# Sync queue in the expert-table stream: where the waits on the low-part splits stand relative to the u-pair reloads, in the `pre` and `main` trips

A Trainium2 kernel in raw Bass, reviewed for correctness before it was run.

## The reference

~~~python
import jax
import jax.numpy as jnp
from jax import lax
import numpy as np
D_MODEL = 1024
BATCH = 1
SEQ = 512
DEPTH = 1
D_MIX = D_MODEL
RMS_EPS = 1e-6
MLSTM_HEADS = 4
MLSTM_DQK = 128
MLSTM_DV = 128
MLSTM_CHUNK = 64
MLA_HEADS = 4
MLA_Q_RANK = 256
MLA_KV_RANK = 128
MLA_NOPE = 128
MLA_ROPE = 64
MLA_DV = 128
MLA_DQK = MLA_NOPE + MLA_ROPE
ATTN_Q_BLOCK = 128
ROPE_THETA = 10000.0
PEER_HEADS = 8
PEER_N_KEYS = 128
PEER_N_EXPERTS = PEER_N_KEYS * PEER_N_KEYS
PEER_D_KEY = 256
PEER_TOPK = 16
PEER_TOKEN_BLOCK = 128
IN_SPLITS = (
    MLSTM_HEADS * MLSTM_DQK,
    MLSTM_HEADS * MLSTM_DQK,
    MLSTM_HEADS * MLSTM_DV,
    MLSTM_HEADS * MLSTM_DV,
    MLSTM_HEADS,
    MLSTM_HEADS,
    MLA_Q_RANK,
    MLA_KV_RANK,
    MLA_ROPE,
)
D_IN = sum(IN_SPLITS)
kernel_name = 'hybrid_mlstm_mla_peer_layer'
def rms_norm(x, g):
    xf = x.astype(jnp.float32)
    y = xf * lax.rsqrt(jnp.mean(xf * xf, axis=-1, keepdims=True) + RMS_EPS)
    return (y * g.astype(jnp.float32)).astype(x.dtype)
def mlstm_group(mq, mk, mv, mo, mi, mf, b_i, b_f, norm_g):
    B, S, _ = mq.shape
    H, L = MLSTM_HEADS, MLSTM_CHUNK
    NC = S // L
    f32 = jnp.float32
    def heads(t, d):
        return t.reshape(B, S, H, d).transpose(0, 2, 1, 3).astype(f32)
    q = heads(mq, MLSTM_DQK)
    k = heads(mk, MLSTM_DQK) * (MLSTM_DQK ** -0.5)
    v = heads(mv, MLSTM_DV)
    i_pre = jnp.moveaxis((mi + b_i).astype(f32), -1, 1)
    log_f = jax.nn.log_sigmoid(jnp.moveaxis((mf + b_f).astype(f32), -1, 1))
    def to_chunks(t):
        return jnp.moveaxis(t.reshape(B, H, NC, L, *t.shape[3:]), 2, 0)
    causal = jnp.tril(jnp.ones((L, L), dtype=bool))
    def chunk_step(carry, xs):
        C, n, m = carry
        qc, kc, vc, ic, fc = xs
        b = jnp.cumsum(fc, axis=-1)
        a = b + m[..., None]
        D = b[..., :, None] - b[..., None, :] + ic[..., None, :]
        D = jnp.where(causal, D, -jnp.inf)
        m_t = jnp.maximum(a, jnp.max(D, axis=-1))
        Dw = jnp.exp(D - m_t[..., None])
        aw = jnp.exp(a - m_t)
        s = jnp.einsum('bhtd,bhsd->bhts', qc, kc) * Dw
        num = aw[..., None] * jnp.einsum('bhtd,bhde->bhte', qc, C) + jnp.einsum('bhts,bhse->bhte', s, vc)
        den = aw * jnp.einsum('bhtd,bhd->bht', qc, n) + jnp.sum(s, axis=-1)
        h = num / jnp.maximum(jnp.abs(den), jnp.exp(-m_t))[..., None]
        bL = b[..., -1]
        g = bL[..., None] - b + ic
        m_new = jnp.maximum(bL + m, jnp.max(g, axis=-1))
        decay = jnp.exp(bL + m - m_new)
        w = jnp.exp(g - m_new[..., None])
        C_new = decay[..., None, None] * C + jnp.einsum('bhs,bhsd,bhse->bhde', w, kc, vc)
        n_new = decay[..., None] * n + jnp.einsum('bhs,bhsd->bhd', w, kc)
        return (C_new, n_new, m_new), h
    init = (jnp.zeros((B, H, MLSTM_DQK, MLSTM_DV), f32),
            jnp.zeros((B, H, MLSTM_DQK), f32),
            jnp.zeros((B, H), f32))
    xs = (to_chunks(q), to_chunks(k), to_chunks(v), to_chunks(i_pre), to_chunks(log_f))
    _, h = lax.scan(chunk_step, init, xs)
    h = jnp.moveaxis(h, 0, 2).reshape(B, H, S, MLSTM_DV).transpose(0, 2, 1, 3)
    h = rms_norm(h, norm_g.reshape(H, MLSTM_DV)).reshape(B, S, H * MLSTM_DV)
    return (jax.nn.sigmoid(mo.astype(f32)) * h).astype(mq.dtype)
def apply_rope(t, cos, sin):
    nope, rp = t[..., :MLA_NOPE], t[..., MLA_NOPE:]
    half = MLA_ROPE // 2
    r1, r2 = rp[..., :half], rp[..., half:]
    rot = jnp.concatenate([r1 * cos - r2 * sin, r1 * sin + r2 * cos], axis=-1)
    return jnp.concatenate([nope, rot], axis=-1)
def mla_group(cq, ckv, kr, positions, cq_g, w_uq, ckv_g, w_ukv, q_g, k_g):
    B, S, _ = cq.shape
    H = MLA_HEADS
    f32 = jnp.float32
    q = (rms_norm(cq, cq_g) @ w_uq).reshape(B, S, H, MLA_DQK)
    kv = (rms_norm(ckv, ckv_g) @ w_ukv).reshape(B, S, H, MLA_NOPE + MLA_DV)
    k_nope, v = kv[..., :MLA_NOPE], kv[..., MLA_NOPE:]
    k_rope = jnp.broadcast_to(kr[:, :, None, :], (B, S, H, MLA_ROPE))
    k = jnp.concatenate([k_nope, k_rope], axis=-1)
    q = rms_norm(q, q_g)
    k = rms_norm(k, k_g)
    inv_freq = ROPE_THETA ** (-jnp.arange(0, MLA_ROPE, 2, dtype=f32) / MLA_ROPE)
    ang = positions.astype(f32)[..., None] * inv_freq
    cos = jnp.cos(ang)[:, :, None, :].astype(q.dtype)
    sin = jnp.sin(ang)[:, :, None, :].astype(q.dtype)
    q = apply_rope(q, cos, sin).transpose(0, 2, 1, 3)
    k = apply_rope(k, cos, sin).transpose(0, 2, 1, 3)
    v = v.transpose(0, 2, 1, 3)
    QB = ATTN_Q_BLOCK
    NB = S // QB
    scale = MLA_DQK ** -0.5
    key_pos = jnp.arange(S)
    def attend(args):
        q_blk, bi = args
        sc = jnp.einsum('bhqd,bhkd->bhqk', q_blk, k).astype(f32) * scale
        q_pos = bi * QB + jnp.arange(QB)
        sc = jnp.where(key_pos[None, :] <= q_pos[:, None], sc, -jnp.inf)
        p = jax.nn.softmax(sc, axis=-1).astype(v.dtype)
        return jnp.einsum('bhqk,bhkd->bhqd', p, v)
    q_blocks = jnp.moveaxis(q.reshape(B, H, NB, QB, MLA_DQK), 2, 0)
    o = lax.map(attend, (q_blocks, jnp.arange(NB)))
    o = jnp.moveaxis(o, 0, 2).reshape(B, H, S, MLA_DV).transpose(0, 2, 1, 3)
    return o.reshape(B, S, H * MLA_DV)
def peer(h, w_q, keys_1, keys_2, u_table, v_table):
    B, S, D = h.shape
    T = B * S
    TB = PEER_TOKEN_BLOCK
    K = PEER_TOPK
    half = PEER_D_KEY // 2
    def block(xb):
        qry = (xb @ w_q).reshape(TB, PEER_HEADS, PEER_D_KEY)
        s1 = jnp.einsum('thd,nd->thn', qry[..., :half], keys_1)
        s2 = jnp.einsum('thd,nd->thn', qry[..., half:], keys_2)
        v1, i1 = lax.top_k(s1, K)
        v2, i2 = lax.top_k(s2, K)
        cand = (v1[..., :, None] + v2[..., None, :]).reshape(TB, PEER_HEADS, K * K)
        sc, ci = lax.top_k(cand, K)
        idx = (jnp.take_along_axis(i1, ci // K, axis=-1) * PEER_N_KEYS
               + jnp.take_along_axis(i2, ci % K, axis=-1))
        gate = jax.nn.softmax(sc.astype(jnp.float32), axis=-1)
        act = jax.nn.gelu(jnp.einsum('thed,td->the', u_table[idx], xb).astype(jnp.float32), approximate=False)
        return jnp.einsum('the,thed->td', (gate * act).astype(xb.dtype), v_table[idx])
    y = lax.map(block, h.reshape(T // TB, TB, D))
    return y.reshape(B, S, D).astype(h.dtype)
def setup_inputs(seed: int = 0) -> dict:
    key = jax.random.key(seed)
    ks = jax.random.split(key, 24)
    f32 = jnp.float32
    def normal(k, shape, scale):
        return jax.random.normal(k, shape, f32) * scale
    def gain(k, shape):
        return 1.0 + 0.02 * jax.random.normal(k, shape, f32)
    x = jax.random.normal(ks[0], (BATCH, SEQ, D_MODEL), f32)
    offsets = jax.random.randint(ks[1], (BATCH, 1), 0, 1024, dtype=jnp.int32)
    positions = (offsets + jnp.arange(SEQ, dtype=jnp.int32)[None, :]).astype(jnp.int32)
    return {
        'x': x,
        'positions': positions,
        'attn_norm_g': gain(ks[2], (DEPTH, D_MODEL)),
        'w_in': normal(ks[3], (DEPTH, D_MODEL, D_IN), D_MODEL ** -0.5),
        'b_igate': normal(ks[4], (DEPTH, MLSTM_HEADS), 0.1),
        'b_fgate': jnp.linspace(3.0, 6.0, MLSTM_HEADS, dtype=f32)[None, :] + normal(ks[5], (DEPTH, MLSTM_HEADS), 0.1),
        'mlstm_norm_g': gain(ks[6], (DEPTH, MLSTM_HEADS * MLSTM_DV)),
        'cq_norm_g': gain(ks[7], (DEPTH, MLA_Q_RANK)),
        'w_uq': normal(ks[8], (DEPTH, MLA_Q_RANK, MLA_HEADS * MLA_DQK), MLA_Q_RANK ** -0.5),
        'ckv_norm_g': gain(ks[9], (DEPTH, MLA_KV_RANK)),
        'w_ukv': normal(ks[10], (DEPTH, MLA_KV_RANK, MLA_HEADS * (MLA_NOPE + MLA_DV)), MLA_KV_RANK ** -0.5),
        'q_norm_g': gain(ks[11], (DEPTH, MLA_DQK)),
        'k_norm_g': gain(ks[12], (DEPTH, MLA_DQK)),
        'w_out': normal(ks[13], (DEPTH, D_MIX, D_MODEL), D_MIX ** -0.5),
        'ffn_norm_g': gain(ks[14], (DEPTH, D_MODEL)),
        'peer_w_q': normal(ks[15], (DEPTH, D_MODEL, PEER_HEADS * PEER_D_KEY), D_MODEL ** -0.5),
        'peer_keys_1': normal(ks[16], (DEPTH, PEER_N_KEYS, PEER_D_KEY // 2), (PEER_D_KEY // 2) ** -0.5),
        'peer_keys_2': normal(ks[17], (DEPTH, PEER_N_KEYS, PEER_D_KEY // 2), (PEER_D_KEY // 2) ** -0.5),
        'peer_u': normal(ks[18], (DEPTH, PEER_N_EXPERTS, D_MODEL), D_MODEL ** -0.5),
        'peer_v': normal(ks[19], (DEPTH, PEER_N_EXPERTS, D_MODEL), PEER_HEADS ** -0.5),
    }
def reference(x, positions, attn_norm_g, w_in, b_igate, b_fgate, mlstm_norm_g, cq_norm_g, w_uq,
              ckv_norm_g, w_ukv, q_norm_g, k_norm_g, w_out, ffn_norm_g, peer_w_q, peer_keys_1,
              peer_keys_2, peer_u, peer_v):
    split_idx = [int(s) for s in np.cumsum(IN_SPLITS)[:-1]]
    for l in range(DEPTH):
        h = rms_norm(x, attn_norm_g[l])
        proj = h @ w_in[l]
        mq, mk, mv, mo, mi, mf, cq, ckv, kr = jnp.split(proj, split_idx, axis=-1)
        y_m = mlstm_group(mq, mk, mv, mo, mi, mf, b_igate[l], b_fgate[l], mlstm_norm_g[l])
        y_a = mla_group(cq, ckv, kr, positions, cq_norm_g[l], w_uq[l], ckv_norm_g[l], w_ukv[l],
                        q_norm_g[l], k_norm_g[l])
        mixed = jnp.concatenate([y_m.astype(x.dtype), y_a.astype(x.dtype)], axis=-1)
        x = x + mixed @ w_out[l]
        h = rms_norm(x, ffn_norm_g[l])
        x = x + peer(h, peer_w_q[l], peer_keys_1[l], peer_keys_2[l], peer_u[l], peer_v[l])
    return x
_drawn_inputs = setup_inputs
def setup_inputs(seed=0):
    import zlib
    import numpy as np
    out = dict(_drawn_inputs(seed))
    spreads = {}
    factors = {'b_igate': 64.0,
     'mlstm_norm_g': 26.317,
     'cq_norm_g': 6.922,
     'ckv_norm_g': 5.536,
     'q_norm_g': 6.882,
     'k_norm_g': 6.886,
     'ffn_norm_g': 8.0}
    for name, (base, spread) in spreads.items():
        noise = np.random.default_rng([zlib.crc32(name.encode()), seed]).standard_normal(out[name].shape)
        drawn = base * np.exp(spread * noise) if base else spread * noise
        out[name] = jnp.asarray(drawn.astype(out[name].dtype))
    for name, factor in factors.items():
        out[name] = (out[name] * factor).astype(out[name].dtype)
    return out
~~~

## The kernel before

This version passed the check below.

Parts that the change does not touch are left out, as marked.

~~~python
import itertools
from contextlib import ExitStack
import concourse.bass as bass
import numpy as np
from concourse import mybir
F32 = mybir.dt.float32
F32R = mybir.dt.float32r
I32 = mybir.dt.int32
U32 = mybir.dt.uint32
ALU = mybir.AluOpType
ACT = mybir.ActivationFunctionType
AX_X = mybir.AxisListType.X
P = 128
D = 1024
S = 512
TB = S // P
KD = D // P
H = 4
DH = 128
ROPE = 64
HALF = ROPE // 2
DQK = DH + ROPE
QR, KVR = 256, 128
D_IN = 4 * H * DH + 2 * H + QR + KVR + ROPE
COL_G = 4 * H * DH
NW = D_IN - COL_G
N_Q = 2 * H
N_KV = N_Q + QR
N_KR = N_KV + KVR
UNIT = 2 * DH
UNITS = COL_G // UNIT
EPS = 1e-6
PH = 8
NK = 128
TOPK = 16
NEG = -1e30
LOWEST = -3.0e38
TWO_PI = 2.0 * np.pi
MAGIC = 1.5 * 2.0**23
RUNS = []
# ... lines 41 to 49 left out
CAND = _pos
C_ID, C_IOTA, C_MIN, C_NEG, C_FREQ, C_GQ, C_GK = 0, 128, 256, 384, 512, 544, 736
C_OFF = 928
C_W = 960
PACK = float(2**15)
V_ATT, V_ML, V_CQ, V_CKV, V_BI, V_BF = 0, 8, 12, 14, 15, 16
V_W = 17
E_BLOCKS = NK
GROUP = 4
PAIR = 2 * GROUP
V_RING = 8
GROUPS = E_BLOCKS // GROUP
KEPT = 3
SAVED = E_BLOCKS - KEPT * GROUP
ND = S - P
NE = 32
NA = ND - NE
T1 = P + NE
SLOTS = PH * TOPK
CHUNK = 32
CHUNKS = NA // CHUNK
BATCH = 4
BATCHES = NA // BATCH
PRE_BODY, PRE_TRIPS = 4, 18
MAIN_BODY, MAIN_TRIPS = 8, 6
OH_RING = 4
RING = 4
MAIN_BATCHES = 16
PER_BLOCK = 3 * KD
PER_BATCH = MAIN_BODY * PER_BLOCK // MAIN_BATCHES
BATCHES_IN = [(2 * j, 2 * j + 1) for j in range(MAIN_BODY)]
PRE = PRE_BODY * PRE_TRIPS
POST = PRE + MAIN_BODY * MAIN_TRIPS
POOL_FIRST, SHARE_FROM = 16, 20
Z_BANKS = 2
POST_ADDS = 1
LEAD = 3
assert E_BLOCKS - POST == 2 * RING and PRE_BODY == RING and MAIN_BODY % RING == 0
assert MAIN_BATCHES * MAIN_TRIPS >= BATCHES > MAIN_BATCHES * (MAIN_TRIPS - 1) and MAIN_BATCHES * BATCH == 2 * CHUNK
EXP_TRIP, TRI_TRIP = PRE_TRIPS - 3, PRE_TRIPS - 2
NORM_AT, TAB_AT = 62, 68
SHARED = list(range(SHARE_FROM, POST, 2))
DOTS = [""] * POST + ["aa"] * 4 + [""] * 4
for _n in range(POST):
    if _n + 2 in SHARED:
        DOTS[_n] = "aa"
for _n in [*range(PRE - 25, PRE, 2), *range(PRE + 1, PRE + 32, 2), PRE + 4, PRE + 14, PRE + 24]:
    DOTS[_n] += "b"
for _n in [*range(PRE - 14, PRE, 4), *range(PRE + 32, POST)]:
    DOTS[_n] += "a"
U_DOTS = SLOTS + NE
GATHERS = 2 * U_DOTS
for _n in range(POST + 4, E_BLOCKS):
    DOTS[_n] = "w" * POST_ADDS
ALL_DOTS = "".join(DOTS)
# ... lines 105 to 107 left out
ORDER = [(kind, ALL_DOTS[:x].count(kind)) for x, kind in enumerate(ALL_DOTS)]
def dots_before(n):
    return len("".join(DOTS[:n]))
DOTS_PRE = dots_before(PRE)
GELU_TRIP = 4
ADDS_LEFT = GATHERS - dots_before(E_BLOCKS)
ADD_GROUPS = GROUPS - 2
def adds_of(g):
    return g * ADDS_LEFT // ADD_GROUPS - (g - 1) * ADDS_LEFT // ADD_GROUPS if g <= ADD_GROUPS else 0
assert "b" not in "".join(DOTS[PRE + GELU_TRIP * MAIN_BODY:])
PIECE_SIZE = 1800
CHOOSE_SIZES = (400, 2400, 1000, 3100, 1000, 1900, 600, 3350, 3350, 3350, 3350, 200, 400, 700)
Y_BANKS = (4, 5, 6, 7, 2, 3, 0, 1)
LAG_T, LAG_V = 2, 4
# ... lines 122 to 162 left out
JOBS = front_jobs()
INDEX = {name: n for n, (name, _) in enumerate(JOBS)}
ENGINE_OF = dict(JOBS)
NTH = {name: sum(e == eng for _, e in JOBS[: n + 1]) for n, (name, eng) in enumerate(JOBS)}
D_OFF = [0, 512, 896, 1152]
D_ALL = 1280
MID = 11
WO_AT = 5
LAST_OF_UNIT = [(n, h) for n in ("mq", "mk") for h in (1, 3)] + [(n, i, TB - 1) for n in ("mv", "mo") for i in (0, 1)]
def build(nc, a):
    ctx = ExitStack()
    with ctx:
# ... lines 175 to 177 left out
        def sem(name):
            return ctx.enter_context(nc.semaphore(name))
        fence = ctx.enter_context(nc.sbuf_tensor("whole_sbuf", [P, (212800 // 4)], F32))
        ps = ctx.enter_context(nc.psum_tensor("banks", [P, 8, 512], F32))
# ... lines 182 to 288 left out
        ROW_KB = {kb: at(f"rows_{kb}", kb, [P, D]) for kb in (110, 114, 195, 199, 38, 42, 46, 50, 162, 118, 122, 126, 130, 34, 177)}
        WIDE, MAIN, POST_KB, LATE = (110, 114, 195, 199, 38, 42, 46, 50), (110, 114, 195, 199), (162, 110, 114), (118, 122, 126, 130, 34, 177)
        U_WIDE = DOTS_PRE // len(WIDE) * len(WIDE)
        POST_TURNS = 3
        U_LATE = U_DOTS + POST_TURNS * len(POST_KB)
        U_SLOT = [WIDE[s % len(WIDE)] if s < U_WIDE else MAIN[s % len(MAIN)] if s < U_DOTS
                  else POST_KB[(s - U_DOTS) % len(POST_KB)] if s < U_LATE
                  else (LATE + POST_KB)[(s - U_LATE) % (len(POST_KB) + len(LATE))] for s in range(len(ORDER))]
        U_ROWS = len(WIDE)
        U_NTH = [U_SLOT[:s].count(U_SLOT[s]) for s in range(len(ORDER))]
        U_BEFORE = [max([x for x in range(s) if U_SLOT[x] == U_SLOT[s]], default=None) for s in range(len(ORDER))]
        V_KB = (62, 66, 38, 42, 46, 50, 54, 58)
# ... lines 301 to 308 left out
        w32 = at("w32", 197, [P, GROUP, NA])
        w_hi = [at(f"w_hi{q}", kb, [P, GROUP, NA], F32R) for q, kb in enumerate((186, 166))]
        w_lo = [at(f"w_lo{q}", kb, [P, GROUP, NA], F32R) for q, kb in enumerate((191.5, 171.5))]
        yT = at("yT", 86, [P, KD, ND])
        h2_first = ps[:, 2:4, :].rearrange("p b d -> p (b d)")
        act_d = nc.dram_tensor("act_scratch", [GROUPS, P, GROUP, NA], F32).ap()
        h2x_d = nc.dram_tensor("h2x_scratch", [NE, D], F32).ap()
        gate_d = nc.dram_tensor("gate_scratch", [NK // PAIR, P, CHUNKS, PAIR, CHUNK], F32).ap()
        consts_in = sem("consts_in")
        x_in = [sem(f"x_in{t}") for t in range(TB)]
        c_in = sem("c_in")
        wi_in = [sem(f"wi_in{i}") for i in range(3)]
        chi_ready = sem("chi_ready")
        clo_ready = sem("clo_ready")
        wihi_ready = sem("wihi_ready")
        wihi_half = sem("wihi_half")
        wilo_ready = sem("wilo_ready")
        hhi_ready = sem("hhi_ready")
        keys_in = sem("keys_in")
        pos_in = sem("pos_in")
        wsmall_in = sem("wsmall_in")
        wout_in = sem("wout_in")
        wohi_ready = sem("wohi_ready")
        wolo_ready = sem("wolo_ready")
        mixhi_ready = sem("mixhi_ready")
        gain_in = sem("gain_in")
        wq_in = [sem(f"wq_in{i}") for i in range(3)]
        wqhi_ready = sem("wqhi_ready")
        wqlo_ready = sem("wqlo_ready")
        bank_done = sem("bank_done")
        freed = {"A": sem("bank_freed_scalar"), "D": sem("bank_freed_vector")}
        dve_step = sem("dve_step")
        one_ready = sem("one_ready")
        x_sq = sem("x_sq")
        exp_ready = sem("exp_ready")
        var_ready = sem("var_ready")
        root_ready = sem("root_ready")
        vecs_in = sem("vecs_in")
        xT_in = [sem(f"xT_in{k}") for k in range(KD)]
        hlo_ready = sem("hlo_ready")
        rr_ready = sem("rr_ready")
        mqk_scaled = sem("mqk_scaled")
        fabs_ready = sem("fabs_ready")
        ln_ready = sem("ln_ready")
        m_ready = sem("m_ready")
        em_ready = sem("em_ready")
        c_sq = sem("c_sq")
        c_ready = sem("c_ready")
        kr_ready = sem("kr_ready")
        qk_sq = sem("qk_sq")
        ang_ready = sem("ang_ready")
        trig_ready = sem("trig_ready")
        ones_ready = sem("ones_ready")
        dpre_ready = sem("dpre_ready")
        dexp_ready = sem("dexp_ready")
        den_ready = sem("den_ready")
        h_scaled = sem("h_scaled")
        h_sq_ready = sem("h_sq_ready")
        h_root = sem("h_root")
        h_normed = sem("h_normed")
        qk_ready = sem("qk_ready")
        pad_ready = sem("pad_ready")
        rowmax_ready = sem("rowmax_ready")
        mixed_ready = sem("mixed_ready")
        x2_ready = sem("x2_ready")
        x2_sq = sem("x2_sq")
        h2_ready = sem("h2_ready")
        h2hi_ready = sem("h2hi_ready")
        h2lo_ready = sem("h2lo_ready")
        gate_pre = sem("gate_pre")
        gate_exp = sem("gate_exp")
        tri_ready = sem("tri_ready")
        triT_done = sem("triT_done")
        u_in = [sem(f"u_in{m}") for m in range(2)]
        uhi_ready = sem("uhi_ready")
        ulo_pool = sem("ulo_pool")
        ulo_dve = sem("ulo_dve")
        z_done = sem("z_done")
        act_ready = sem("act_ready")
        act_saved = [sem(f"act_saved{i}") for i in range(RING)]
        oh_ready = sem("oh_ready")
        oh_square = sem("oh_square")
        oh_scalar = sem("oh_scalar")
        tab_ready = sem("tab_ready")
        gate_done = sem("gate_done")
        gate_staged = sem("gate_staged")
        gate_saved = [sem(f"gate_saved{i}") for i in range(2)]
        v_in = [sem(f"v_in{m}") for m in range(V_RING // 2)]
        actg_in = [sem(f"actg_in{i}") for i in range(2)]
        gates_in = sem("gates_in")
        pairs_in = [sem(f"gate_pairs_in{m}") for m in range(2)]
        vhi_ready = sem("vhi_ready")
        vlo_ready = sem("vlo_ready")
        w_ready = sem("w_ready")
        whi_ready = sem("whi_ready")
        wlo_ready = sem("wlo_ready")
        y_done = sem("y_done")
        v_done = sem("v_done")
        y_added = sem("y_added")
        idx_ready = sem("idx_ready")
        ug_in = {kb: sem(f"rows_in_{kb}") for kb in ROW_KB}
        g1_in = sem("g1_in")
        yT_ready = sem("yT_ready")
        yT_turned = sem("yT_turned")
        dot_done = sem("dot_done")
        h2_placed = sem("h2_placed")
        h2x_saved = sem("h2x_saved")
        h2x_in = sem("h2x_in")
        idx1_ready = sem("idx1_ready")
        idx1_in = sem("idx1_in")
        z1_ready = sem("z1_ready")
        share_open = sem("share_open")
        z0_ready = sem("z0_ready")
        out_saved = sem("out_saved")
        def bank(job):
            return ps[:, INDEX[job] % 8, :]
        def arrived(eng, job):
            eng.wait_ge(bank_done, INDEX[job] + 1)
        def emptied(eng, job):
            eng.wait_ge(freed[ENGINE_OF[job]], NTH[job])
        def free(ins, job):
            ins.then_inc(freed[ENGINE_OF[job]], 1)
        def gate_bank(b):
            return ps[:, 4 + b % 4, :].rearrange("p (w n) -> p w n", w=BATCH)
        def lo_slot(n):
            return n % 4 if n < POST else n % 2
        def wait_ulo(eng, i, base, body):
            if isinstance(i, int):
                n = i * body + base
                if n < POOL_FIRST:
                    eng.wait_ge(ulo_pool, n + 1)
                elif n < SHARE_FROM:
                    eng.wait_ge(ulo_dve, n + 1 - POOL_FIRST)
                elif n in SHARED:
                    eng.wait_ge(ulo_pool, POOL_FIRST + SHARED.index(n) + 1)
                else:
                    eng.wait_ge(ulo_dve, n + 1 - POOL_FIRST - sum(m < n for m in SHARED))
            elif base % 2 == 0:
                eng.wait_ge(ulo_pool, i * (body // 2) + (POOL_FIRST + (base - SHARE_FROM) // 2 + 1))
            else:
                eng.wait_ge(ulo_dve, i * (body // 2) + (SHARE_FROM - POOL_FIRST + (base - SHARE_FROM - 1) // 2 + 1))
        def staged_at(b):
            chunk, t0 = divmod(b * BATCH, CHUNK)
            return stage[chunk][:, :, t0:t0 + BATCH]
        block = ctx.enter_context(nc.Block())
        @block.sync
        def _(sp):
            w_v = a["w_in"].rearrange("(k p) n -> p k n", p=P)
            def load_unit(r):
                if r >= 3:
                    sp.wait_ge(wilo_ready, r - 2)
                sp.dma_start(wi_raw[:, r % 3, :, :], w_v[:, :, r * UNIT:(r + 1) * UNIT]).then_inc(wi_in[r % 3], 16)
            load_unit(0)
            sp.dma_start(vecs[:, 0:V_W], a["vecs"]).then_inc(vecs_in, 16)
            for k in range(KD):
                sp.dma_start(xT[:, k, :], a["xT"][:, k, :]).then_inc(xT_in[k], 16)
            sp.dma_start(c_raw[:], w_v[:, :, COL_G:D_IN]).then_inc(c_in, 16)
            sp.dma_start(consts[:], a["consts"]).then_inc(consts_in, 16)
            sp.dma_start(sel[:], a["head_rows"]).then_inc(consts_in, 16)
            for t in range(TB):
                sp.dma_start(x_res[:, t, :], a["x"][t * P:(t + 1) * P, :]).then_inc(x_in[t], 16)
            load_unit(1)
            load_unit(2)
            sp.dma_start(keysT[:], a["keysT"]).then_inc(keys_in, 16)
            arrived(sp, ("c", TB - 1))
            sp.dma_start(w_uq[:], a["w_uq"].rearrange("(k p) n -> p k n", p=P)).then_inc(wsmall_in, 16)
            sp.dma_start(w_ukv[:], a["w_ukv"]).then_inc(wsmall_in, 16)
            sp.dma_start(pos_i[:], a["positions"]).then_inc(pos_in, 16)
            for r in range(3, UNITS):
                load_unit(r)
            arrived(sp, ("S", H - 1, TB - 1))
            sp.dma_start(w_out[:], a["w_out"].rearrange("(k p) n -> p k n", p=P)).then_inc(wout_in, 16)
            arrived(sp, ("pv", *attention_units()[-1]))
            sp.dma_start(ffn_gain[:], a["ffn_gain"]).then_inc(gain_in, 16)
            wq_v = a["w_q"].rearrange("(k p) n -> p k n", p=P)
            for h in range(PH):
                if h == 1:
                    sp.wait_ge(mixed_ready, 1)
                if h == 2:
                    arrived(sp, ("out", TB - 1, 1))
                if h >= 3:
                    sp.wait_ge(wqlo_ready, h - 2)
                sp.dma_start(wq_raw[h % 3][:], wq_v[:, :, h * UNIT:(h + 1) * UNIT]).then_inc(wq_in[h % 3], 16)
                if h == 1:
                    sp.wait_ge(h2_ready, 2)
                    sp.dma_start(h2x_d, h2_nat[0:NE, H2_SLOT[1], :]).then_inc(h2x_saved, 16)
            def load_u(pair, m):
                sp.dma_start(u_raw[:, 2 * m:2 * m + 2, :, :].rearrange("p n k e -> p (n k e)"),
                             a["uT"][bass.ds(pair, 1)].rearrange("o p n k e -> (o p) (n k e)")).then_inc(u_in[m], 16)
            sp.wait_ge(wqlo_ready, PH)
            arrived(sp, ("qry", PH - 2, 1))
            for m in range(2):
                load_u(m, m)
            def save_act(n, j, g):
                sp.wait_ge(act_ready, n + 1)
                sp.dma_start(act_d[bass.ds(g, 1), :, j % GROUP, :].rearrange("o p t -> (o p) t"),
                             act_out[:, j % RING, :]).then_inc(act_saved[j % RING], 16)
            def pre(i):
                for j in range(PRE_BODY):
                    n = i * PRE_BODY + j
                    wait_ulo(sp, i, j, PRE_BODY)
                    if j % 2:
                        load_u(i * (PRE_BODY // 2) + (j + 3) // 2, j // 2)
                    if not (isinstance(n, int) and n < 2):
                        save_act(n - 2, j + 2, i * (PRE_BODY // GROUP) + (j - 2) // GROUP)
            for i in range(SHARE_FROM // PRE_BODY):
                pre(i)
                if i == 0:
                    sp.wait_ge(h2_placed, 1)
                    sp.wait_ge(h2x_saved, 16)
                    for x in range(P // NE):
                        sp.dma_start(h2x[x * NE:(x + 1) * NE, :], h2x_d).then_inc(h2x_in, 16)
            with sp.Fori(SHARE_FROM // PRE_BODY, PRE_TRIPS) as i:
                pre(i)
            def save_gates(i, chunk):
                sp.wait_ge(gate_staged, i * MAIN_BATCHES + (chunk + 1) * CHUNK // BATCH)
                sp.dma_start(gate_d[:, :, bass.ds(i * 2 + chunk, 1)].rearrange("g p o n t -> p g (o n t)"),
                             stage[chunk][:].rearrange("p (g n) t -> p g (n t)", n=PAIR)).then_inc(gate_saved[chunk], 16)
            def main(i, last=False):
                for j in range(MAIN_BODY):
                    n = i * MAIN_BODY + (PRE + j)
                    wait_ulo(sp, i, PRE + j, MAIN_BODY)
                    if j % 2:
                        load_u(i * (MAIN_BODY // 2) + (PRE + j + 3) // 2, j % 4 // 2)
                    if not isinstance(n, int) or n - 2 < SAVED:
                        save_act(n - 2, j + 2, i * (MAIN_BODY // GROUP) + (PRE + j - 2) // GROUP)
                    if j == MAIN_BODY // 2 + 1 and not last:
                        save_gates(i, 0)
                    if j == 1 and not (isinstance(i, int) and i == 0):
                        save_gates(i - 1, 1)
            sp.wait_ge(tri_ready, 2 * (TB - 1) + 1)
            for y in range(P // NE):
                sp.dma_start(g1[y * NE:(y + 1) * NE, :], tri[0:NE, 0, 0, y * NE:(y + 1) * NE]).then_inc(g1_in, 16)
            main(0)
            with sp.Fori(1, MAIN_TRIPS - 1) as i:
                main(i)
            main(MAIN_TRIPS - 1, last=True)
            def load_v(pair, m):
                sp.dma_start(v_pairs[m][:].rearrange("p n d -> p (n d)"),
                             a["v_pairs"][bass.ds(pair, 1)].rearrange("o p n d -> (o p) (n d)")).then_inc(v_in[m], 16)
            def load_act(g, q):
                sp.dma_start(act_in[q][:], act_d[bass.ds(g, 1)].rearrange("o p n t -> (o p) n t")
                             ).then_inc(actg_in[q], 16)
            def load_pair(pair, m):
                sp.dma_start(gate_pairs[m][:].rearrange("p c n t -> p (c n t)"),
                             gate_d[bass.ds(pair, 1)].rearrange("o p c n t -> (o p) (c n t)")
                             ).then_inc(pairs_in[m], 16)
            def half_pair(pair, half):
                return gate_d[pair, :, :, half * GROUP:(half + 1) * GROUP, :].rearrange("p c n t -> p c (n t)")
            def post_load_u(n):
                wait_ulo(sp, 0, n, 1)
                wait_ulo(sp, 0, n + 1, 1)
                load_u((n + 4) // 2, n % 4 // 2)
            save_gates(MAIN_TRIPS - 1, 0)
            post_load_u(POST)
            sp.wait_ge(z_done, POST)
            load_v(SAVED // 2, 0)
            post_load_u(POST + 2)
            for q in range(RING):
                sp.wait_ge(act_saved[q], 16 * SAVED // RING)
            sp.wait_ge(gate_saved[1], 16 * (CHUNKS // 2))
            sp.wait_ge(gate_saved[0], 16 * (CHUNKS + 1) // 2)
            sp.dma_start(gates[:].rearrange("p c n t -> p c (n t)"), half_pair(SAVED // PAIR, 1)).then_inc(gates_in, 16)
            load_v(SAVED // 2 + 1, 1)
            load_pair(NK // PAIR - 1, 0)
            load_v(SAVED // 2 + 2, 2)
            sp.wait_ge(z_done, E_BLOCKS)
            load_v(SAVED // 2 + 3, 3)
            def second(p, r, pair):
                if not isinstance(p, int) or p + 2 < GROUPS:
                    sp.wait_ge(w_ready, p + 1)
                    if not isinstance(p, int) or p + 2 >= KEPT:
                        load_act(p + (2 - KEPT), r % 2)
                if r % 2 == 0:
                    if not isinstance(p, int) or p + 4 < GROUPS:
                        load_pair(pair, (r // 2 + 1) % 2)
                    elif p + 3 < GROUPS:
                        m = (r // 2 + 1) % 2
                        sp.dma_start(gate_pairs[m][:, :, 0:GROUP, :].rearrange("p c n t -> p c (n t)"),
                                     half_pair(SAVED // PAIR, 0)).then_inc(pairs_in[m], 16)
                for j in range(0, GROUP, 2):
                    b = p * GROUP + (j + V_RING)
                    if isinstance(p, int) and b >= E_BLOCKS:
                        continue
                    sp.wait_ge(v_done, p * GROUP + (j + 2))
                    n = p * 2 + (j + V_RING) // 2
                    n = n + SAVED // 2 if isinstance(p, int) and b < E_BLOCKS - SAVED else n + (SAVED - E_BLOCKS) // 2
                    load_v(n, r % 2 * 2 + j // 2)
            for p in range(4):
                second(p, p, p // 2)
            with sp.Fori(1, GROUPS // 4 - 1) as i:
                for r in range(4):
                    second(i * 4 + r, r, i * 2 + r // 2)
            for p in range(GROUPS - 4, GROUPS):
                second(p, p % 4, p // 2)
            sp.wait_ge(dot_done, GATHERS)
            sp.dma_start(a["out"][0:P, :], x_res[:, 0, :]).then_inc(out_saved, 16)
            for o in range(6):
                half, t = o // 3, 1 + o % 3
                ds = slice(half * 512, (half + 1) * 512)
                sp.wait_ge(y_added, o + 1)
                sp.dma_start(a["out"][t * P:(t + 1) * P, ds], x_res[:, t, ds]).then_inc(out_saved, 16)
            sp.wait_ge(out_saved, 16 * 7)
        @block.gpsimd
        def _(pool):
            def split_unit(r):
                pool.wait_ge(wihi_ready, r + 1)
                if r == 0:
                    pool.wait_ge(wihi_half, 1)
                nc.gpsimd.tensor_tensor(wi_lo[:, r % 2, :, :], wi_raw[:, r % 3, :, :],
                                        wi_hi[:, r % 2, :, :].bitcast(F32), ALU.subtract).then_inc(wilo_ready, 1)
            nc.gpsimd.memset(ones_sq[:], 1.0).then_inc(rr_ready, 1)
            def scale_heads(rows, last):
                emptied(pool, ("rr",))
                emptied(pool, last)
                nc.gpsimd.tensor_tensor(rows[:], rows[:], r_row[:].unsqueeze(1).to_broadcast([P, H, S]), ALU.mult
                                        ).then_inc(mqk_scaled, 1)
            for r in range(6):
                split_unit(r)
                if r == 3:
                    scale_heads(mqT, ("mq", H - 1))
            scale_heads(mkT, ("mk", H - 1))
            pool.wait_ge(kr_ready, 1)
            nc.gpsimd.memset(v_aug[:, :, :, DH:DH + 1], 1.0).then_inc(ones_ready, 1)
            for r in range(6, UNITS):
                split_unit(r)
            def over_width(ap):
                u = ap.rearrange("p (t h) -> p t h", h=H).unsqueeze(3)
                return u.to_broadcast([P, TB, H, DH])
            num = numall[:, :, :, 0:DH]
            arrived(pool, ("mo", 1, TB - 1))
            for x in (1, 3):
                nc.gpsimd.memset(qkT[ROPE:P, x, :, :], 0.0).then_inc(pad_ready, 1)
            pool.wait_ge(pad_ready, 2)
            emptied(pool, ("num", H - 1, 1))
            pool.wait_ge(den_ready, 1)
            nc.gpsimd.tensor_tensor(num, num, over_width(stat[:, 13, 0:16]), ALU.mult).then_inc(h_scaled, 1)
            pool.wait_ge(h_scaled, 1)
            nc.gpsimd.tensor_tensor(h_sq[:], num, num, ALU.mult).then_inc(h_sq_ready, 1)
            def split_out(k):
                pool.wait_ge(wohi_ready, k + 1)
                nc.gpsimd.tensor_tensor(wo_lo[:, k, :], w_out[:, k, :], wo_hi[k].bitcast(F32),
                                        ALU.subtract).then_inc(wolo_ready, 1)
            for k in range(KD // 2):
                split_out(k)
            pool.wait_ge(h_root, 1)
            nc.gpsimd.tensor_tensor(num, num, over_width(stat[:, 7, 0:16]), ALU.mult).then_inc(h_normed, 1)
            pool.wait_ge(h_normed, 1)
            nc.gpsimd.tensor_tensor(mixed[:, :, 0:H * DH].rearrange("p t (h d) -> p t h d", h=H), num,
                                    og[:].rearrange("p t (h d) -> p t h d", h=H), ALU.mult).then_inc(mixed_ready, 1)
            for k in range(KD // 2, KD):
                split_out(k)
            for h in range(PH):
                pool.wait_ge(wqhi_ready, h + 1)
                nc.gpsimd.tensor_tensor(wq_lo[h % 2][:], wq_raw[h % 3][:], wq_hi[h % 2][:].bitcast(F32),
                                        ALU.subtract).then_inc(wqlo_ready, 1)
            def split_u(n):
                pool.wait_ge(uhi_ready, n + 1)
                if n == 3:
                    arrived(pool, ("qry", PH - 1, 1))
                nc.gpsimd.tensor_tensor(u_lo[:, n % 4, :, :], u_raw[:, n % 4, :, :],
                                        u_hi[:, n % 4, :, :].bitcast(F32), ALU.subtract).then_inc(ulo_pool, 1)
            v_flat = a["v"].rearrange("n p d -> (n p) d")
            def gather_u(s):
                if U_BEFORE[s] is not None:
                    pool.wait_ge(dot_done, U_BEFORE[s] + 1)
                kind, x = ORDER[s]
                if kind == "b" and x == 0:
                    pool.wait_ge(idx1_ready, 1)
                    for y in range(P // NE):
                        nc.gpsimd.dma_start(idx1[y * NE:(y + 1) * NE, :], idx1n[0:NE, y * NE:(y + 1) * NE]
                                            ).then_inc(idx1_in, 16)
                    pool.wait_ge(idx1_in, 16 * (P // NE))
                if s == U_DOTS:
                    pool.wait_ge(gate_saved[1], 16 * (CHUNKS // 2))
                if s == U_LATE:
                    pool.wait_ge(z_done, E_BLOCKS)
                at_x = idx0[:, x:x + 1] if kind in "av" else idx1[:, x:x + 1]
                nc.gpsimd.indirect_dma_start(
                    ROW_KB[U_SLOT[s]][:], None, a["u"] if kind in "ab" else v_flat,
                    bass.IndirectOffsetOnAxis(ap=at_x, axis=0)).then_inc(ug_in[U_SLOT[s]], 16)
            for n in range(POOL_FIRST):
                split_u(n)
            pool.wait_ge(idx_ready, 1)
            s = 0
            for n in range(len(DOTS)):
                while s < len(ORDER) and (U_BEFORE[s] is None or U_BEFORE[s] < dots_before(n)):
                    gather_u(s)
                    s += 1
                if n + 2 in SHARED:
                    pool.wait_ge(share_open, SHARED.index(n + 2) + 1)
                    split_u(n + 2)
            while s < len(ORDER):
                gather_u(s)
                s += 1
        @block.scalar
        def _(act):
            roots = [0]
            def root(cols):
                roots[0] += 1
                act.wait_ge(var_ready, roots[0])
                nc.scalar.activation(cols, cols, ACT.Sqrt).then_inc(root_ready, 1)
            def copy(out, src):
                return nc.scalar.activation(out, src, ACT.Copy)
            def round_unit(r):
                act.wait_ge(wi_in[r % 3], r // 3 * 16 + 16)
                if r >= 2:
                    arrived(act, LAST_OF_UNIT[r - 2])
                copy(wi_hi[:, r % 2, :, :], wi_raw[:, r % 3, :, :]).then_inc(wihi_ready, 1)
            act.wait_ge(one_ready, 1)
            nc.scalar.activation(stat[:, 15, 31:32], stat[:, 15, 31:32], ACT.Sqrt)
            act.wait_ge(wi_in[0], 16)
            copy(wi_hi[:, 0, 0:KD // 2, :], wi_raw[:, 0, 0:KD // 2, :]).then_inc(wihi_ready, 1)
            act.wait_ge(vecs_in, 16)
            for k in range(KD):
                act.wait_ge(xT_in[k], 16)
                nc.scalar.activation(hT_hi[:, k, :], xT[:, k, :], ACT.Copy,
                                     scale=vecs[:, V_ATT + k:V_ATT + k + 1]).then_inc(hhi_ready, 1)
            for t in range(TB):
                act.wait_ge(x_in[t], 16)
                nc.scalar.activation(x_junk[:], x_res[:, t, :], ACT.Square,
                                     accum_out=stat[:, 0, t:t + 1]).then_inc(x_sq, 1)
                act.wait_ge(x_sq, t + 1)
            root(stat[:, 1, 0:TB])
# ... lines 733 to 906 left out
            def trip(i, exp_after=None):
                for j in range(PRE_BODY):
                    n = i * PRE_BODY + j
                    round_u(n + LEAD, j + LEAD, isinstance(n, int) and n + LEAD < RING)
                    gelu(n, j, isinstance(i, int) and i == 0)
# ... lines 912 to 918 left out
            with act.Fori(EXP_TRIP + 1, PRE_TRIPS) as i:
                trip(i)
            round_u(PRE + LEAD, LEAD)
            act.wait_ge(dot_done, U_WIDE)
            def take_gates(i, b, first):
# ... lines 924 to 940 left out
            def main(i, first=False, last=False):
                for j in range(MAIN_BODY):
                    n = i * MAIN_BODY + (PRE + j)
                    if not last or i * MAIN_BATCHES + 2 * j < BATCHES:
                        take_gates(i, 2 * j, first)
# ... lines 946 to 951 left out
                    if isinstance(i, int) and i == GELU_TRIP and j == 2:
                        act.wait_ge(dot_done, dots_before(PRE + GELU_TRIP * MAIN_BODY))
                        nc.scalar.activation(z1[:], z1[:], ACT.Gelu).then_inc(z1_ready, 1)
            main(0, True)
# ... lines 956 to 994 left out
        def _(dve):
# ... lines 996 to 1405 left out
            sizes = itertools.cycle(CHOOSE_SIZES)
            for n in range(POOL_FIRST - 2, PRE):
                while done < (n - POOL_FIRST + 3) * PIECE_SIZE:
                    done += next(sizes)
# ... lines 1410 to 1435 left out
            for i in range(MAIN_TRIPS):
                for j in range(MAIN_BODY):
                    splits_and_dots(PRE + i * MAIN_BODY + j)
                    for n in range(2):
                        if i * MAIN_BATCHES + 2 * j + 2 + n < BATCHES:
# ... lines 1441 to 1518 left out
        def _(pe):
# ... lines 1520 to 1754 left out
            for n in range(SHARE_FROM):
                if n < Z_BANKS:
                    emptied(pe, JOBS[(len(JOBS) - 1) // 8 * 8 + n][0])
                first_product(n, n, 0, n, 1, first=n < Z_BANKS)
            with pe.Fori(SHARE_FROM // PRE_BODY, TRI_TRIP) as i:
                for j in range(PRE_BODY):
                    first_product(i * PRE_BODY + j, j, i, j, PRE_BODY)
            for n in range(TRI_TRIP * PRE_BODY, PRE):
                if n == (TRI_TRIP + 1) * PRE_BODY - 2:
                    pe.wait_ge(tri_ready, 2 * (TB - 1) + 1)
                    for t in range(TB - 1):
# ... lines 1766 to 1780 left out
            def main(i, first=False, last=False):
                for j in range(MAIN_BODY):
                    between = [((b + 1) * PER_BATCH - 1 - j * PER_BLOCK,
                                lambda b=b: gate_matrices(i, b, first and b < 4))
                               for b in BATCHES_IN[j] if not last or i * MAIN_BATCHES + b < BATCHES]
                    first_product(i * MAIN_BODY + (PRE + j), j, i, PRE + j, MAIN_BODY, between=between)
            main(0, True)
            with pe.Fori(1, MAIN_TRIPS - 1) as i:
# ... lines 1789 to 1842 left out
def kernel(x, positions, attn_norm_g, w_in, b_igate, b_fgate, mlstm_norm_g, cq_norm_g, w_uq, ckv_norm_g,
# ... lines 1844 to 1892 left out
    aps = {k: nc.dram_tensor("in_" + k, v.shape, mybir.dt.from_np(v.dtype), kind="ExternalInput").ap()
           for k, v in arrays.items()}
    aps["out"] = nc.dram_tensor("y", (S, D), mybir.dt.float32, kind="ExternalOutput").ap()
# ... lines 1896 to 1899 left out
~~~

## The change

The sync engine streams expert blocks two at a time into the four-slot `u_raw` ring, and issues a reload only on odd steps. The change moves `wait_ulo` into the branch that issues the reload, so the queue waits once per pair instead of once per block. Even steps can then go straight to saving the activation block, guarded by `act_ready`. The aim is fewer sequencer waits and earlier activation saves in both the `pre` and the `main` trips.

~~~diff
--- before.py
+++ after.py
@@ -505,10 +505,10 @@
                              act_out[:, j % RING, :]).then_inc(act_saved[j % RING], 16)
             def pre(i):
                 for j in range(PRE_BODY):
                     n = i * PRE_BODY + j
-                    wait_ulo(sp, i, j, PRE_BODY)
                     if j % 2:
+                        wait_ulo(sp, i, j, PRE_BODY)
                         load_u(i * (PRE_BODY // 2) + (j + 3) // 2, j // 2)
                     if not (isinstance(n, int) and n < 2):
                         save_act(n - 2, j + 2, i * (PRE_BODY // GROUP) + (j - 2) // GROUP)
             for i in range(SHARE_FROM // PRE_BODY):
@@ -526,10 +526,10 @@
                              stage[chunk][:].rearrange("p (g n) t -> p g (n t)", n=PAIR)).then_inc(gate_saved[chunk], 16)
             def main(i, last=False):
                 for j in range(MAIN_BODY):
                     n = i * MAIN_BODY + (PRE + j)
-                    wait_ulo(sp, i, PRE + j, MAIN_BODY)
                     if j % 2:
+                        wait_ulo(sp, i, PRE + j, MAIN_BODY)
                         load_u(i * (MAIN_BODY // 2) + (PRE + j + 3) // 2, j % 4 // 2)
                     if not isinstance(n, int) or n - 2 < SAVED:
                         save_act(n - 2, j + 2, i * (MAIN_BODY // GROUP) + (PRE + j - 2) // GROUP)
                     if j == MAIN_BODY // 2 + 1 and not last:
~~~

## The check

The check is the build for the chip, then a run in the instruction-level simulator with its race detector on. The run must end, and the outputs must be finite and agree with the reference within bounds. The ways it can end:

A. it passes
B. a data race: two accesses to the same memory (SBUF, PSUM or DRAM) that nothing orders, a PSUM bank conflict among them
C. a semaphore race: a wait that different increments can meet, or an increment or clear that is not ordered with a wait and can change what the wait sees
D. deadlock or hang: instructions wait on each other for ever, whether the build finds the cycle, the simulator stops, or the run times out
E. NaN or inf turns up in an output or on the way
F. wrong values: finite, but they differ from the reference by more than the check allows
G. a read of memory that was never written or still holds another tile's data, or an access out of bounds
H. the build refuses the kernel: no space, an operand or instruction that the hardware rules do not allow, or a check of the builder such as low-precision accumulation
I. the chip stops the program with an error

## The review, before the run

**u_raw ring, the highest risk.** On odd step n, `load_u` loads the pair (n+3)//2 into `u_raw[:, 2 * m:2 * m + 2, :, :]`. Those slots hold blocks n-1 and n. Each block has two readers: the scalar engine's rounding into `u_hi`, and the split that computes `u_raw - u_hi` into `u_lo`. The reload must come after both splits.

The engine that splits a block depends on n, as `wait_ulo` shows:
- n < 16: both blocks of a pair are split on GpSimd. The odd wait is `ulo_pool >= n + 1`, and the increments come in block order, so it covers n-1. Safe.
- n = 16..19: both are on Vector, with `ulo_dve >= n - 15`. Safe for the same reason.
- n >= 20, n < POST = 120: `SHARED` is every even block. Even blocks are split on GpSimd (`ulo_pool`), odd ones on Vector (`ulo_dve`). The odd wait says nothing about the even block.

First case: `Fori` trip i = 5, j = 1, n = 21. The remaining wait is `ulo_dve >= 2*5 - 5 = 5`, which is the split of block 21. The load is pair 12, blocks 24 and 25, into slots 0 and 1. Slot 0 holds block 20, which GpSimd reads in `split_u(20)` and signals with `ulo_pool` reaching 17. The last `ulo_pool` value sync waits for is now 16, at n = 15. The removed even wait was the one asking for 17. The same gap recurs at odd n = 21..71 and 73..119, 50 reloads in all.

**Is there another path from `split_u(n-1)` to this DMA?**
- Through Scalar: Vector's split of n needs `uhi_ready`. Rounding runs `LEAD` = 3 ahead of gelu, so it can know products only up to about n-4. Not enough.
- Through `save_act`: the even step before waits `act_ready >= n - 2`, so block n-3 is finished. Block n-1 is not covered. The odd step's own save stands after the load.
- Through the gathers: Vector's dots wait for rows that GpSimd gathers. Dots up to step n-3 use rows whose slots were freed 8 (later 4) dots earlier. Those gathers are issued before `split_u(n-1)` in the GpSimd stream, so they prove nothing about it.
- `share_open` and `dot_done` are waits made by GpSimd, so they order it after others and not the reverse.
- An explicit wait on `ulo_pool` in the omitted Vector code could close the gap. Nothing shown suggests one, since Vector does not need GpSimd's low part.

The engines run independent streams ordered only by semaphores (the Trainium skill, "Trainium Architecture — The Big Picture"). The DMA write to slot (n-1)%4 and the GpSimd read of it are therefore unordered. `post_load_u` confirms the contract: it waits for both `n` and `n + 1` before reloading.

**Checked and found safe.**
- `u_in[m]` counts: reload n needs the split of n, hence Scalar's rounding, hence the earlier load of that slot pair. Two loads never share the semaphore in flight.
- `save_act` on even steps still waits `act_ready`, which is what protects `act_out`.
- Wait arithmetic: for n = 73 the integer form gives 73+1-16-27 = 31, and the `Fori` form gives 4+26+1 = 31.
- Tail: `post_load_u(120)` waits on blocks 120 and 121, both Vector. `load_v` waits `z_done >= POST`.
- No deadlock: waits were only removed.
- Shapes, dtypes, space and initial writes are untouched.

**Numerics.** If the reload landed first, `split_u` would subtract block n-1's high part from block n+3's raw data. That would be badly wrong, yet finite. GpSimd usually finishes while Vector does its two dots, so values may well survive. The race detector, looking at ordering, should report first.

The place that deserves the least trust is the odd-only `wait_ulo(sp, i, j, PRE_BODY)` in `pre` once i reaches 5, and its twin in `main`.

Chances: A 10%, B 85%, C 1%, D 1%, E 0.5%, F 1.5%, G 0.5%, H 0.3%, I 0.2%.

Forecast: B

## The result

The version failed with a data race.

~~~text
RaceCondition: Single-core race (core 0)
WRITE(u_raw_121) without proper synchronization with prior op READ(u_raw_121) which is Pool instruction #64, but this WRITE is only synchronized with Pool instructions through #55. The current op is SDMA packets on HWDGE queue of SP (qSPDynamicHW) engines 0,1,2,3,4,5,6,7,8,9,10,11,12,13,14,15 (#74 on engine 0).
Prior Instruction I-956 :  PL TensorTensor wait:S[uhi_ready]>=21 out=[dt.float32r@u_lo_123_set:[[4096, 128], [1, 1024]]] in=[dt.float32@u_raw_121_set:[[4096, 128], [1, 1024]], dt.float32@u_hi_122_set:[[4096, 128], [1, 1024]]] op=AluOpType.subtract  update:S[ulo_pool]++1
Current Instruction I-356 :  SP DMACopy out=[dt.float32@u_raw_121_set:[[4096, 128], [1, 2048]], R64[SP_bcreg0_lo:SP_bcreg0_hi]] in=[dt.float32@in_uT_set:R[SP_tmp_354][[2048, 128], [1, 2048]], R64[SP_bcreg0_lo:SP_bcreg0_hi]] queue=qSPDynamicHW mode=Copy oob_is_err=True cce_op=AluOpType.bypass single_packet=False ant_dge_precooked=True  update:S[u_in0]+=16
~~~

## The repair

A later version passed the same check. Against the failing version:

~~~diff
--- before.py
+++ after.py
@@ -500,53 +500,53 @@
             for m in range(2):
                 load_u(m, m)
             def save_act(n, j, g):
                 sp.wait_ge(act_ready, n + 1)
                 sp.dma_start(act_d[bass.ds(g, 1), :, j % GROUP, :].rearrange("o p t -> (o p) t"),
                              act_out[:, j % RING, :]).then_inc(act_saved[j % RING], 16)
             def pre(i):
                 for j in range(PRE_BODY):
                     n = i * PRE_BODY + j
+                    wait_ulo(sp, i, j, PRE_BODY)
                     if j % 2:
-                        wait_ulo(sp, i, j, PRE_BODY)
                         load_u(i * (PRE_BODY // 2) + (j + 3) // 2, j // 2)
                     if not (isinstance(n, int) and n < 2):
                         save_act(n - 2, j + 2, i * (PRE_BODY // GROUP) + (j - 2) // GROUP)
             for i in range(SHARE_FROM // PRE_BODY):
                 pre(i)
                 if i == 0:
                     sp.wait_ge(h2_placed, 1)
                     sp.wait_ge(h2x_saved, 16)
                     for x in range(P // NE):
                         sp.dma_start(h2x[x * NE:(x + 1) * NE, :], h2x_d).then_inc(h2x_in, 16)
-            with sp.Fori(SHARE_FROM // PRE_BODY, PRE_TRIPS) as i:
+            for i in range(SHARE_FROM // PRE_BODY, PRE_TRIPS):
                 pre(i)
             def save_gates(i, chunk):
                 sp.wait_ge(gate_staged, i * MAIN_BATCHES + (chunk + 1) * CHUNK // BATCH)
                 sp.dma_start(gate_d[:, :, bass.ds(i * 2 + chunk, 1)].rearrange("g p o n t -> p g (o n t)"),
                              stage[chunk][:].rearrange("p (g n) t -> p g (n t)", n=PAIR)).then_inc(gate_saved[chunk], 16)
             def main(i, last=False):
                 for j in range(MAIN_BODY):
                     n = i * MAIN_BODY + (PRE + j)
+                    wait_ulo(sp, i, PRE + j, MAIN_BODY)
                     if j % 2:
-                        wait_ulo(sp, i, PRE + j, MAIN_BODY)
                         load_u(i * (MAIN_BODY // 2) + (PRE + j + 3) // 2, j % 4 // 2)
                     if not isinstance(n, int) or n - 2 < SAVED:
                         save_act(n - 2, j + 2, i * (MAIN_BODY // GROUP) + (PRE + j - 2) // GROUP)
                     if j == MAIN_BODY // 2 + 1 and not last:
                         save_gates(i, 0)
                     if j == 1 and not (isinstance(i, int) and i == 0):
                         save_gates(i - 1, 1)
             sp.wait_ge(tri_ready, 2 * (TB - 1) + 1)
             for y in range(P // NE):
                 sp.dma_start(g1[y * NE:(y + 1) * NE, :], tri[0:NE, 0, 0, y * NE:(y + 1) * NE]).then_inc(g1_in, 16)
             main(0)
-            with sp.Fori(1, MAIN_TRIPS - 1) as i:
+            for i in range(1, MAIN_TRIPS - 1):
                 main(i)
             main(MAIN_TRIPS - 1, last=True)
             def load_v(pair, m):
                 sp.dma_start(v_pairs[m][:].rearrange("p n d -> p (n d)"),
                              a["v_pairs"][bass.ds(pair, 1)].rearrange("o p n d -> (o p) (n d)")).then_inc(v_in[m], 16)
             def load_act(g, q):
                 sp.dma_start(act_in[q][:], act_d[bass.ds(g, 1)].rearrange("o p n t -> (o p) n t")
                              ).then_inc(actg_in[q], 16)
             def load_pair(pair, m):
~~~

## Which parts matter

Each of these was run through the same check:

- the repair without its part at lines 521 to 521 (from `with sp.Fori(SHARE_FROM // PRE_BODY, PRE_TRIPS) as i:`) of the failing version: passed the check
- the repair without its part at lines 543 to 543 (from `with sp.Fori(1, MAIN_TRIPS - 1) as i:`) of the failing version: passed the check
- only the part of the repair at lines 509 to 510 (from `if j % 2:`) of the failing version: failed with a data race, as before
- only the part of the repair at lines 521 to 521 (from `with sp.Fori(SHARE_FROM // PRE_BODY, PRE_TRIPS) as i:`) of the failing version: failed with a data race, as before
- only the part of the repair at lines 530 to 531 (from `if j % 2:`) of the failing version: failed with a data race, as before
- only the part of the repair at lines 543 to 543 (from `with sp.Fori(1, MAIN_TRIPS - 1) as i:`) of the failing version: failed with a data race, as before

## Why

**The fault.** In `pre` and `main` the call to `wait_ulo` now stands under `if j % 2:`, so the sync queue waits only for the split of an odd block before it reloads the pair. The reload writes two slots of `u_raw`, those of blocks n-1 and n. One wait is enough while both blocks are split on the same engine, because then the later increment implies the earlier one. From block `SHARE_FROM` = 20 to `POST` - 1 = 119 that no longer holds. Even blocks are in `SHARED`, are split by GpSimd and count in `ulo_pool`. Odd blocks count in `ulo_dve`. The odd wait therefore leaves the even split unordered.

**How the message comes about.**
- The reader waits `S[uhi_ready]>=21`. `split_u` waits for `n + 1`, so this is `split_u(20)`, which reads slot 0.
- The writer covers 2048 elements per partition, which is two slots, and updates `u_in0`, so m = 0. The first reload of slot 0 after that read is at trip i = 5, j = 1, n = 21. It brings pair 5*2 + (1+3)//2 = 12, blocks 24 and 25.
- Before it, sync waits `ulo_dve` >= 5*2 + (4 - 10 + 1) = 5, which is block 21. The dropped wait for block 20 was `ulo_pool` >= 5*2 + (16 - 10 + 1) = 17.
- The last `ulo_pool` value sync had waited for is 16, at n = 15. In the printed GpSimd code, `split_u(15)` is followed by the first eight gathers, one for each row buffer of `WIDE`, and then by `split_u(20)`. That is nine instructions on, and 64 - 55 = 9. "Only synchronized with Pool instructions through #55" thus fits `split_u(15)`, if the tool does not number the waits between the two. No path had carried knowledge of `split_u(20)` to the sync queue.

**What removes it.** Moving `wait_ulo` back in front of `if j % 2:` does, and it is needed in both functions. Only lines 509 to 510 restored still raced, and so did only lines 530 to 531. With `pre` repaired, the expected next case is n = 73: block 72 needs `ulo_pool` >= 43, while the last wait, for block 70, asked for 42. The text of that failure is not shown, so this is counted from the code.

This is a cure and not a silencing. The restored wait is on the increment that the split itself posts, so the DMA cannot be issued before GpSimd has finished reading.

**What has nothing to do with it.** The two changes from `sp.Fori` to Python `range` play no part. Each alone still raced, and the repair passed without the first and also without the second. The kernel before the change has both waits in place and both `Fori` loops, and it passed. The smallest repair among those run is therefore the two moved waits, which is the code of the kernel before.

**Not settled.** The message shows one pair of accesses. The other 49 odd reloads from n = 23 to n = 119 are expected from the same arithmetic, but the message names only the first, and the Vector code is left out. Whether the values would have come out wrong is not shown.

## On a chip

The code leaves the same hole on a chip: if the reload lands in slot 0 before GpSimd has read it, `split_u(20)` subtracts block 20's high part from block 24's data and the low part is silently wrong. The Trainium skill's "The Big Picture" page calls unsynchronised concurrent access by independent engines a real hazard. How often the DMA would win the race is shown by nothing above.

## The review in hindsight

The review was right, and named the very pair the tool reported: the reload at n = 21 against `split_u(20)`, with 17 needed and 16 last waited for on `ulo_pool`. What decided it was dividing the blocks by which engine splits them, instead of accepting that a later block's wait covers an earlier one. It then tried the indirect paths through Scalar, `save_act` and the gathers. The message agrees that none of them helps at n = 21, since sync's knowledge of GpSimd ends at #55.

One remark has no support: "GpSimd usually finishes while Vector does its two dots". The order of splits and dots on Vector is in code left out, and no timing was shown. The forecast did not rest on it.

## What to carry to other kernels

When a wait is thinned out so that one covers several items, check that every dropped item is signalled by the same semaphore, in order, from the same engine, or is ordered before the reuse by another path. Where the producing engine alternates with the index, a later item's count by itself proves nothing about the earlier one. Evaluate the wait on both sides of each boundary where the work moves to another engine, here blocks 16, 20 and 120. If the same edit is made in two loops, check both: here restoring either one alone still raced.
